# A change to a kernel

A Trainium2 kernel in raw Bass. Each change is traced through the code before it is run; then its result is given, and at the end why.

## The inputs

From the reference program:

~~~python
D_MODEL = 1024
BATCH = 1
SEQ = 256
DEPTH = 1
EPS = 1e-6
HG_HEADS = 8
HG_KDIM = 128
HG_VDIM = 128
HG_CHUNK = 64
HG_WIDTH_K = HG_HEADS * HG_KDIM
HG_WIDTH_V = HG_HEADS * HG_VDIM
MLA_HEADS = 8
MLA_Q_RANK = 384
MLA_KV_RANK = 256
MLA_NOPE = 128
MLA_ROPE = 64
MLA_VDIM = 128
MLA_QK_DIM = MLA_NOPE + MLA_ROPE
ROPE_THETA = 10000.0
Q_BLOCK = 128
N_BRANCH = 2
IN_SPLITS = (HG_WIDTH_K, HG_WIDTH_K, HG_WIDTH_V, HG_WIDTH_V, MLA_Q_RANK, MLA_KV_RANK, MLA_ROPE, D_MODEL, D_MODEL)
IN_COLS = sum(IN_SPLITS)
N_GROUPS = 8
EXPERTS_PER_GROUP = 8
N_EXPERTS = N_GROUPS * EXPERTS_PER_GROUP
TOP_K_IN_GROUP = 2
EXPERT_FF = 512
MOE_BLOCK = 128
HEAD_DIM = 64
MOBA_HEADS = 8
MOBA_BLOCK = 256
MOBA_TOPK = 3
MOBA_Q_CHUNK = 8
DSA_HEADS = 8
DSA_TOPK = 256
DSA_Q_CHUNK = 16
IDX_HEADS = 8
IDX_DIM = 64
MEM_LEN = 256
X_HEADS = 4
X_HEAD_DIM = 128
RMS_EPS = 1e-6
N_BRANCH_2 = 3
MOBA_W = MOBA_HEADS * HEAD_DIM
DSA_W = DSA_HEADS * HEAD_DIM
X_W = X_HEADS * X_HEAD_DIM
NEG_INF = -jnp.inf
def setup_inputs(seed=0):
    out = dict(first_inputs(seed))
    for name, value in second_inputs(seed + 1).items():
        if name != "x":
            out[name + "_2"] = value
    return out
def setup_inputs(seed=0):
    import zlib
    import numpy as np
    out = dict(_drawn_inputs(seed))
    spreads = {}
    factors = {'hg_out_norm_w': 3.606,
     'mla_q_norm_w': 8.0,
     'mla_kv_norm_w': 6.854,
     'router_group_b': 3.869,
     'router_expert_b': 8.0,
     'g_in_2': 5.936,
     'b_merge_2': 8.0,
     'g_mem_2': 8.0}
    for name, (base, spread) in spreads.items():
        noise = np.random.default_rng([zlib.crc32(name.encode()), seed]).standard_normal(out[name].shape)
        drawn = base * np.exp(spread * noise) if base else spread * noise
        out[name] = __import__('jax').numpy.asarray(drawn.astype(out[name].dtype))
    for name, factor in factors.items():
        out[name] = (out[name] * factor).astype(out[name].dtype)
    return out
~~~

## The kernel

This version passes the check below. Parts that the changes do not touch are left out, as marked.

~~~python
from contextlib import ExitStack
import numpy as np
import concourse.bass as bass
from concourse import mybir
F32 = mybir.dt.float32
F32R = mybir.dt.float32r
I32 = mybir.dt.int32
U32 = mybir.dt.uint32
ALU = mybir.AluOpType
ACT = mybir.ActivationFunctionType
AX = mybir.AxisListType
P = 128
S = 256
NT = S // P
D = 1024
KC = D // P
# ... lines 17 to 21 left out
SLOT = 4096
# ... lines 23 to 32 left out
SEL = 128
TOPK = 64
LEVELS = [1, 2, 4, 8, 16, 32, 64]
C_ID, C_EPS, C_VEC, C_CAUS, C_TRI = 0, 128, 136, 336, 464
# ... lines 37 to 42 left out
V_ATT, V_FFN, V_IN2, V_MEM, V_HGN, V_LB0, V_LB1, V_LB, V_OML, V_QN, V_KVN, V_BM, V_FIN, V_MID = (
    0, 8, 16, 24, 32, 40, 48, 56, 64, 72, 75, 80, 104, 112)
def shape_constants():
# ... lines 46 to 52 left out
    for n, b in enumerate(LEVELS[:NSMALL - 1]):
        pair = (r // (2 * b) == q // (2 * b)) & (r % (2 * b) < b) & (q % (2 * b) >= b)
# ... lines 55 to 174 left out
    before = {"hv1": "cl", "cl": "hg0", "hg0": "hg1", "hg1": "ga0", "ga0": "ga1", "ga1": "gb0", "gb0": "gb1"}
# ... lines 176 to 307 left out
    for name, arg, _ in PLAN:
# ... lines 309 to 318 left out
def count_uses():
    n = dict.fromkeys(("P0", "P1", "A", "B"), 0)
    turn = 0
    for name, arg, regions in PLAN:
        use = {}
# ... lines 324 to 337 left out
NC_G = len(CHUNKS_G)
PAIRS = GROUPS // 2
def build(nc, ins, out):
    with ExitStack() as ctx:
        def sb(name, shape, dt=F32):
            return ctx.enter_context(nc.sbuf_tensor(name, shape, dt))
        def sem(name):
            return ctx.enter_context(nc.semaphore(name))
        ring = sb("ring", [P, SLOTS, SLOT])
        X = sb("X", [P, NT, D])
# ... lines 348 to 350 left out
        vec, rbias = consts[:, C_VEC:C_VEC + 128], consts[:, C_VEC + 128:C_CAUS]
        spare = sb("spare", [P, SLOT])
        early = sb("early", [P, 2048])
        rope1 = early[:, 1792:2048].rearrange("p (a n) -> p a n", a=4)
# ... lines 355 to 358 left out
        def area(a, *shape, off=0):
            n = int(np.prod(shape))
            ap = arena[:, a * 2048 + off:a * 2048 + off + n]
            if len(shape) == 1:
                return ap
            names = "abcd"[:len(shape)]
            kw = {names[i]: shape[i] for i in range(len(shape))}
            return ap.rearrange(f"p ({' '.join(names)}) -> p {' '.join(names)}", **kw)
# ... lines 367 to 372 left out
        for b in LEVELS[1:]:
            totals[b] = area(1, HH * S // b, off=HH * S - 2 * (HH * S // b))
# ... lines 375 to 377 left out
        cT = early[:, 0:1280].rearrange("p (a n) -> p a n", a=5)
        kpe2 = early[:, 1280:1536].rearrange("p (t n) -> p t n", t=NT)
        kpeT = early[:, 1536:1792]
        qn, kn, vm = area(0, HH, S), area(1, HH, S), area(3, NT, D)
        qpe, qpeT = area(5, NT, 512), area(5, 4, S, off=1024)
# ... lines 383 to 385 left out
        att_w, xw = area(8, 8, off=2040), area(9, KC, 2 * S)
        xT_raw = xw[:, :, 0:S]
        xjunk = area(0, NT, D)
        ones, root_diag, root_row = area(1, P), area(1, NT, P, off=P), area(1, S, off=3 * P)
# ... lines 390 to 392 left out
        xs = [area(10, KC, SEL, off=1024 * i) for i in range(2)]
        gs, hid, hidT = area(11, FF), area(11, FF, off=512), area(11, 4, P, off=1024)
        selTs = area(11, S, off=1536)
        ysb = area(13, D)
        fifth = area(13, 2, 1024)
        x_squares = area(13, 4, 512)
        selA = area(12, NT, EG, CAP, off=1088)
        selW = area(12, NT, EG, CAP, off=1344)
        L = area(12, NT, 72)
        lrow = area(12, NT, 8, off=256)
        PAD = NEXP + EG
        masked, marked = area(12, NT, NEXP, off=1600), area(12, NT, NEXP, off=1728)
# ... lines 405 to 411 stand in the diff
        xT_mid, junk, junk2 = area(10, KC, S), area(12, NT, D), area(2, NT, D)
        mid_ones, mid_diag, mid_row = area(11, P), area(11, NT, P, off=P), area(11, S, off=3 * P)
        qkT = {"iq": area(2, 4, S), "dq": area(2, 4, S, off=1024), "dk": area(3, 4, S),
               "mq": area(3, 4, S, off=1024), "mk": area(4, 4, S)}
        ikT = area(4, S, off=1024)
        ikr = area(4, NT, P, off=1280)
        iw = area(4, NT, 8, off=1536)
        dv, mv = area(5, NT, 512), area(5, NT, 512, off=1024)
        soft_2, prT_2 = area(6, 2, 1024), area(7, 2, 8, P)
        xqT, xkT = area(8, 4, S), area(13, 4, S, off=1024)
        xva, xvb = (a.rearrange("p (t n) -> p t n", t=NT) for a in (rt_sb[:, 0:512], spare[:, 0:512]))
        ropeA, ropeB = area(9, NT, 512, off=1024), area(13, NT, 512)
        relu_s = area(8, 2, 512, off=1024)
        sg = {"mg": area(10, 4, S), "dg": area(10, 4, S, off=1024), "xg": area(11, 4, S)}
# ... lines 426 to 431 left out
        h_sums["y"] = [area(13, 4, P, off=1536), area(10, 4, P), area(13, 4, P, off=1024), area(10, 4, P, off=512)]
# ... lines 433 to 435 left out
        w_5, w_7, w_8 = ([area(a, 4, 256, off=1024 * i) for i in range(2)] for a in (5, 7, 8))
        first_sums = {n: (w_spare, w_5)[i % 2] for i, n in enumerate(FIRST[:-6])}
        first_sums |= {"wa0": w_7, "wa1": w_8, "wb0": w_7, "wb1": w_8}
        first_sums |= {"wo0": [area(11, 4, 256, off=1024), area(13, 4, 256)],
                       "wo1": [area(10, 4, 256, off=1024), area(11, 4, 256, off=1024)]}
        w_sums = [[x.rearrange("p (k n) -> p k n", k=4) for x in t] for t in
                  ((spare[:, 2560:3584], area(9, 1024), area(11, 1024, off=1024)),
# ... lines 443 to 446 left out
        kept_1, kept_2 = (score[:, 0:256], dmask[:, 0:256]), (early[:, 0:256], early[:, 256:512])
        wa_out = area(5, 4, S)
        wrow, wrow_f = consts[:, C_LEV:C_LEV + D], area(8, D, off=1024)
        ps = {"P0": ctx.enter_context(nc.psum_tensor("psP0", [P, 1024], F32)),
              "P1": ctx.enter_context(nc.psum_tensor("psP1", [P, 1024], F32)),
              "A": ctx.enter_context(nc.psum_tensor("psA", [P, 1024], F32)),
              "B": ctx.enter_context(nc.psum_tensor("psB", [P, 1024], F32))}
# ... lines 454 to 468 left out
        squares, roots = sem("squares"), sem("roots")
# ... lines 470 to 479 left out
        rt_max, rt_exp, rt_mask = sem("rt_max"), sem("rt_exp"), sem("rt_mask")
        rt_max2, rt_exp2 = sem("rt_max2"), sem("rt_exp2")
        rounds_ready = sem("rounds_ready")
        chunk_in = [sem(f"chunk_in_{i}") for i in range(4)]
        part_in = sem("part_in")
# ... lines 485 to 490 stand in the diff
        counted = sem("counted")
        xh_made, xh_copied = sem("xh_made"), sem("xh_copied")
        sel_ready, pos_step = sem("sel_ready"), sem("pos_step")
        selW_ready, selT_full, selT_copied = sem("selW_ready"), sem("selT_full"), sem("selT_copied")
        gathered, xs_ready = sem("gathered"), sem("xs_ready")
# ... lines 496 to 512 left out
        def wait_full(e, key, region=None):
            for r, n in USE[key].items():
                if region in (None, r):
                    e.wait_ge(full[r], n)
        def wait_empty(e, key, region=None):
# ... lines 518 to 524 left out
        def may_fill(e, key, region=None):
# ... lines 526 to 528 left out
        def bc(ap, shape, axis):
            return ap.unsqueeze(axis).broadcast_to(shape)
# ... lines 531 to 534 left out
        def unit_ap(name):
            slot, _, _, (_, _, _, cols, kc) = unit_at[name]
            return ring[:, slot, 0:kc * cols].rearrange("p (k n) -> p k n", k=kc)
# ... lines 538 to 574 left out
        def chunk_of(c):
            return held[c % 4], chunk_in[c % 4]
        SCATTER = [(0, 0, 0), (0, 1, 512), (1, 0, 0), (1, 1, 512)]
        def moe_tensor(pe):
            zG, zU = ps["P0"][:, 0:512], ps["P0"][:, 512:1024]
            zY, zA, zH, zS = ps["P1"], ps["A"], ps["B"][:, 0:512], ps["B"][:, 512:768]
            def gather(first=0, to=KC):
                for k in range(first, to):
                    for t in range(NT):
                        mm = pe.matmul(zA[:, k * P:(k + 1) * P], xnf[:, t, k * P:(k + 1) * P],
# ... lines 585 to 592 stand in the diff
                else:
# ... lines 594 to 606 stand in the diff
                one = consts[:, C_ONE:C_ONE + P]
                for _ in range(n):
                    pe.matmul(ps["B"][:, 768:896], one, one, start=True, stop=True)
            def weights(pair, c, f, j):
                if isinstance(pair, int) and pair == 0 and c == 4 and f == 0 and j < 2:
                    return fifth[:, j]
                return held[c % 4][:, f, j]
            def down(pair, c, half, last=False):
                by_columns = held[c % 4][:, 1].rearrange("p e n -> p (e n)").rearrange("p (h e n) -> p h e n", h=2, e=EG)
                if not last:
                    if isinstance(pair, int) and pair == 0 and c == 4:
                        pe.wait_ge(refill_in, 32)
                    wait_chunk(pair, c)
                elif half == 0:
                    ones_product(4)
                    wait_chunk(pair, c, True)
                for f in range(2):
# ... lines 624 to 628 left out
                    for cols in range(2):
                        if halves and last and cols == 0:
                            pe.wait_ge(third_in, 16)
                        if halves and last and cols == 1:
                            ones_product(3)
                            wait_chunk(pair, c, True)
                        for j in range(EG):
                            mm = pe.matmul(zY[j * CAP:(j + 1) * CAP, cols * 512:(cols + 1) * 512],
                                           hidT[:, 2 * half + f, j * CAP:(j + 1) * CAP],
                                           by_columns[:, cols, j] if halves else
                                           weights(pair, c, f, j)[:, cols * 512:(cols + 1) * 512],
                                           start=(half == 0 and f == 0), stop=(half == 1 and f == 1))
                        if half == 1 and f == 1 and cols == 0:
                            mm.then_inc(y_half, 1)
                mm.then_inc(used, 1)
            def scatter(parts, none=False):
                rows = xnf[:, 0, :] if none else ysb
                for n in parts:
                    t, half, c = SCATTER[n]
                    pe.matmul(zA[:, c:c + 512], selTs[:, t * P:(t + 1) * P],
                              rows[:, half * 512:(half + 1) * 512], start=True, stop=True).then_inc(scattered, 1)
# ... lines 650 to 656 stand in the diff
            def memory_keys(o):
                pe.wait_ge(xk_copied, o) if o else pe.wait_ge(xk_in, 16)
                for k in range(KC):
                    mm = pe.matmul(ps["B"][:, 768:1024], wxk[:, k, o * P:(o + 1) * P], memT[:, k, :],
                                   start=(k == 0), stop=(k == KC - 1))
                mm.then_inc(xk_made, 1)
            def memory_values(t):
                pe.wait_ge(xv_copied, t) if t else pe.wait_ge(xvb_in, 16)
                for k in range(KC):
                    mm = pe.matmul(ps["B"][:, 768:1024], memT[:, k, t * P:(t + 1) * P], wxvb[:, k],
# ... lines 667 to 675 stand in the diff
                for u in range(2):
                    last = end and u == 1
# ... lines 678 to 684 stand in the diff
                    pe.wait_ge(y_copied, it * 2 + 1)
                    pe.wait_ge(selT_copied, it + 1)
                    scatter((0, 1), peeled and it == 0)
                    up(pair, c + 1, zG, xs[u], 1, end)
                    if keys:
                        memory_keys(2 * it - 2)
# ... lines 691 to 693 left out
                    up(pair, c + 2, zU, xs[u], 0, end)
                    if peeled and it == 0:
                        second_head()
                    pe.wait_ge(added, it * 4 + 2)
                    scatter((2, 3), peeled and it == 0)
                    up(pair, c + 3, zU, xs[u], 1, end)
# ... lines 700 to 705 left out
                    gather()
                    if peeled and it == 0:
# ... lines 708 to 721 left out
                    down(pair, c + 4, 0, last)
                    down(pair, c + 5, 1, last)
            wait_empty(pe, ("root_row", "mem"))
            wait_empty(pe, ("rank", 0))
            wait_empty(pe, ("proj", "xva"))
# ... lines 727 to 732 left out
            pe.wait_ge(xs_ready, last * 2 + 2)
# ... lines 734 to 754 left out
        def moe_scalar(act):
# ... lines 756 to 764 left out
            def one_group(it, keys=False, values=False, first=False):
# ... lines 766 to 772 left out
                if first:
                    act.wait_ge(xh_made, 1)
                    act.activation(xva[:, :, P:2 * P], ps["B"][:, 768:1024].rearrange("p (t n) -> p t n", t=NT),
# ... lines 776 to 796 left out
        def route(dve, link, tt):
            iota8 = consts[:, C_IOTA8:C_IOTA8 + 8]
            rev8 = consts[:, C_REV8:C_REV8 + 8]
            other = area(12, NT, 8, off=320)
            place = area(12, NT, 8, off=384)
            rev2 = bc(rev8, [P, NT, 8], 1)
# ... lines 803 to 810 left out
            link(tt(other, rev2, bc(first, [P, NT, 8], 2), ALU.not_equal))
            link(dve.scalar_tensor_tensor(out=masked.rearrange("p t (g e) -> p t g e", g=8), in0=bc(other, [P, NT, 8, 8], 3),
# ... lines 813 to 837 left out
        def weigh(dve, link, tt):
            one0 = area(12, NT, NEXP, off=1856)
# ... lines 840 to 851 left out
                link(dve.scalar_tensor_tensor(out=W[:, t, 0:NEXP], in0=marked[:, t, :], scalar=small[:, 218 + t:219 + t],
                                              in1=one0[:, t, :], op0=ALU.mult, op1=ALU.add))
            link(dve.tensor_copy(W[:, :, NEXP:PAD], W[:, :, 0:EG]))
            link(dve.tensor_scalar(pos[:, :, NEXP:PAD], pos[:, :, 0:EG], -float(CAP), None, ALU.add))
        def select(dve, tt, columns):
            iota = consts[:, C_IOTA:C_IOTA + CAP].unsqueeze(1).unsqueeze(1).broadcast_to([P, NT, EG, CAP])
# ... lines 858 to 878 stand in the diff
                    for u in range(2):
                        it = dve.snap((r * PAIRS + q) * 2 + u)
                        first = q * (2 * EG) + u * EG
                        add(it, 0, 1)
                        dve.wait_ge(sel_ready, it + 1)
                        w4 = W[:, :, bass.ds(first, EG)].unsqueeze(3).broadcast_to([P, NT, EG, CAP])
# ... lines 885 to 892 left out
                        rows(it + 1, xs[1 - u])
# ... lines 894 to 897 left out
            def add_last(n):
                t, half, _ = SCATTER[n]
                dve.wait_ge(scattered, last * 4 + (n + 1))
                dst = X[:, t, half * 512:(half + 1) * 512]
                tt(dst, dst, ps["AB"[t]][:, half * 512:half * 512 + 512], ALU.add).then_inc(added, 1)
            def rows_copy(t):
                r = "AB"[t]
                wait_full(dve, ("norm", "mid"), r)
                tt(xT_mid[:, 4:KC, t * P:(t + 1) * P], ps[r][:, 512:1024].rearrange("p (k n) -> p k n", k=4),
                   bc(vec[:, V_MID + 4:V_MID + KC], [P, 4, P], 2), ALU.mult).then_inc(empty[r], 1)
# ... lines 908 to 918 left out
        def _(sp):
            for n in range(4):
                lo, hi = (0 if n == 0 else 8 + 1024 * n), 8 + 1024 * (n + 1)
                sp.dma_start(first_sb[:, lo:hi], ins[f"first{n}"]).then_inc(xT_in[n], 16)
            sp.dma_start(ring[:, 0, 0:SLOT // 2], ins["u_hf0"]).then_inc(landed[0], 16)
            sp.dma_start(consts[:, 0:C_CAUS], ins["consts"][:, 0:C_CAUS]).then_inc(consts_in, 16)
            for t in range(NT):
                sp.dma_start(X[:, t, :], ins["x"][0][t * P:(t + 1) * P, :]).then_inc(x_in[t], 16)
            def load(units, n):
                name, tensor, c0, cols, kc = units[n]
# ... lines 929 to 935 left out
                dst = ring[:, slot, 0:kc * cols].rearrange("p (k n) -> p k n", k=kc)
                src = ins[f"u_{name}"].rearrange("p (k n) -> p k n", k=kc)
                sp.dma_start(dst, src).then_inc(land, 16)
            for n in range(1, len(UNITS_1)):
                if n == 2:
                    sp.dma_start(consts[:, C_CAUS:NLOADED], ins["consts"][:, C_CAUS:]).then_inc(masks_in, 16)
                if UNITS_1[n][0] == "wb0":
                    wait_full(sp, ("cnorm", 0))
                    sp.wait_ge(roped, 1)
                    sp.dma_start(mem[:, :, :], ins["mem_2"][0].rearrange("(t p) d -> p t d", p=P)).then_inc(mem_in, 16)
                if UNITS_1[n][0] == "wo1":
                    wait_full(sp, ("scores", 2))
                    sp.dma_start(memT.rearrange("p k s -> p (k s)"), ins["memT"]).then_inc(memT_in, 16)
                    sp.dma_start(wxvb, ins["u_xvb"].rearrange("p (k n) -> p k n", k=KC)).then_inc(xvb_in, 16)
                    sp.dma_start(wrow, ins["final_norm_w"].unsqueeze(0).broadcast_to([P, D])).then_inc(row_in, 16)
                load(UNITS_1, n)
                if UNITS_1[n][0] == "wa1":
                    sp.wait_ge(spread, 1)
                    sp.dma_start(rtw[:, :, 0:8], ins["router_group_w"][0].rearrange("(k p) n -> p k n", p=P)).then_inc(rt_in, 16)
                    sp.dma_start(rtw[:, :, 8:72], ins["router_expert_w"][0].rearrange("(k p) n -> p k n", p=P)).then_inc(rt_in, 16)
                    wait_full(sp, ("proj", "gb1"))
                    sp.dma_start(wxk, ins["u_xk"].rearrange("p (k n) -> p k n", k=KC)).then_inc(xk_in, 16)
            def before_chunk(c):
# ... lines 959 to 969 stand in the diff
                    if c == 4:
                        sp.wait_ge(half_used, 1)
                        sp.dma_start(dst[:, SLOT // 2:SLOT], src[:, SLOT // 2:SLOT]).then_inc(refill_in, 16)
# ... lines 973 to 988 stand in the diff
                    sp.wait_ge(used, r * (GROUPS * NC_G) + q * (2 * NC_G) + (c - 2))
                    sp.dma_start(both[c // 2 % 2], source(q * NC_G + c // 2)).then_inc(chunk_in[c % 4], 16)
            def last_pair(r):
                q = PAIRS - 1
                pair_loads(r, q, 8)
                for c in range(8, 2 * NC_G):
                    src, dst = source(q * NC_G + c // 2)[:, c % 2 * 2 * SLOT:(c % 2 + 1) * 2 * SLOT], chunk(c)
                    sp.wait_ge(used, r * (GROUPS * NC_G) + q * (2 * NC_G) + (c - 3))
                    if c < 2 * NC_G - 1:
                        sp.dma_start(dst, src).then_inc(chunk_in[c % 4], 16)
                    else:
                        at = SLOT + SLOT // 2
                        sp.dma_start(dst[:, 0:SLOT], src[:, 0:SLOT]).then_inc(part_in, 16)
                        sp.dma_start(dst[:, SLOT:at], src[:, SLOT:at]).then_inc(third_in, 16)
                        sp.dma_start(dst[:, at:], src[:, at:]).then_inc(chunk_in[c % 4], 16)
# ... lines 1004 to 1014 left out
            for n in range(len(UNITS_2)):
                if n < SLOTS_2:
                    sp.wait_ge(used, rounds * (GROUPS * NC_G) - (1 if n < 2 else 0))
                if UNITS_2[n][0] == "um":
                    sp.wait_ge(index_added, 6)
                    sp.dma_start(wrow_f, ins["g_final_2"].unsqueeze(0).broadcast_to([P, D])).then_inc(row_in, 16)
# ... lines 1021 to 1027 left out
        def _(pool):
# ... lines 1029 to 1031 left out
            wait_full(pool, ("proj", "xva"))
            pool.memset(selTs, 0.0).then_inc(no_rows, 1)
        @block.tensor
        def _(pe):
            def transposes(key, src_of, region, n, done=True):
# ... lines 1037 to 1055 left out
            def rows_out(cols):
                return lambda z: [z[:, t * 512:t * 512 + cols] for t in range(NT)]
            def feats_out(z):
                return [z[:, c * S:(c + 1) * S] for c in range(4)]
            def feature_major(key, name, src, kc=8, c0=0, stride=P):
                w = unit_ap(STEP_UNIT.get(name, name))
                proj(key, name, lambda o, k: w[:, k, c0 + o * stride:c0 + o * stride + P],
                     lambda o, k: src[:, k, :], kc, feats_out)
            def token_major(key, name, src, kc=8, w=None, cols=512):
                w = unit_ap(name) if w is None else w
                proj(key, name, lambda o, k: src[:, k, o * P:(o + 1) * P],
                     lambda o, k: w[:, k], kc, rows_out(cols))
# ... lines 1068 to 1143 left out
            for name, arg, _ in PLAN:
# ... lines 1145 to 1160 left out
                elif name == "proj" and arg == "wo1":
                    wait_unit(pe, arg)
                    def first_columns():
                        wait_empty(pe, ("proj", "wo0"))
                        for t, r in enumerate("AB"):
                            transposes(("xT", 0), lambda i, t=t: X[:, t, i * P:(i + 1) * P], r, 4)
                    seven_out(key, arg, "y", ("proj", "wb0"), ("proj", "wb1"), first_columns)
                    pe.wait_ge(x_sum, 1)
                    may_fill(pe, ("xT", 1), "A")
                    for i in range(4, KC):
                        tr = pe.transpose(ps["A"][:, i * P:(i + 1) * P], X[:, 0, i * P:(i + 1) * P], ident)
                    tr.then_inc(full["A"], 1)
                elif name == "proj" and arg == "rt":
# ... lines 1174 to 1183 left out
                    wait_empty(pe, ("proj", "wo1"))
# ... lines 1185 to 1193 left out
                elif name == "proj":
                    unit = STEP_UNIT.get(arg, arg)
                    if arg == "xva":
                        pe.wait_ge(xva_in, 16)
# ... lines 1198 to 1201 left out
                    if arg == "wo0":
                        seven_out(key, arg, "y", ("proj", "wb0"), ("proj", "wb1"))
                        continue
                    if arg == "w20":
                        seven_out(key, arg, "z", ("proj", "ux0"), ("proj", "ux1"))
                        continue
                    if arg in FAST:
# ... lines 1209 to 1215 left out
                        continue
                    if arg == "hf0":
                        r = region_of(key)
                        dsts, w = feats_out(ps[r]), ring[:, 0, 0:SLOT // 2].rearrange("p (k n) -> p k n", k=KC)
# ... lines 1220 to 1239 left out
                    elif arg in ("hv0", "hv1", "hg0", "hg1", "cl"):
                        token_major(key, arg, hT)
                    elif arg == "ch":
                        token_major(key, arg, hT, cols=192)
# ... lines 1244 to 1247 left out
                    elif arg in ("uq0p", "uq1p"):
                        w = ring[:, unit_at[unit][0], 0:3 * 768].rearrange("p (k h c) -> p k h c", k=3, h=4)[:, :, :, P:192]
                        token_major(key, arg, cT, kc=3, w=w, cols=256)
                    elif arg in ("kn0", "kn1"):
                        feature_major(key, arg, cT[:, 3:5, :], kc=2, c0=512 * int(arg[2]))
                    elif arg in ("vm0", "vm1"):
                        i = int(arg[2])
                        token_major(key, arg, cT[:, 3:5, :], kc=2, w=unit_ap(unit)[:, :, 512 * i:512 * i + 512])
# ... lines 1256 to 1259 left out
                    elif arg in ("wb0", "wb1"):
# ... lines 1261 to 1263 left out
                    elif arg in ("iq", "dq", "dk", "dv", "mq", "mk", "mv"):
                        if arg == "iq" and upto:
                            pe.wait_ge(raw_copied, upto // 8 + upto // 12)
                            wait_empty(pe, ("norm", "mid"), "A" if upto == 8 else "B")
                        if arg == "dq":
                            wait_empty(pe, ("root_row", "mid"))
                        token_major(key, arg, xT_mid if arg == "iq" else hT)
                    elif arg == "ikw":
                        token_major(key, arg, xT_mid, cols=72)
                    elif arg in ("xq", "mg", "dg", "xg") or arg[:2] == "gl":
# ... lines 1274 to 1280 stand in the diff
                        if arg[2] == "0":
                            wait_empty(pe, ("pv", last))
                        feature_major(key, arg, sg[kind], kc=4, c0=512 * int(arg[2]))
                    elif arg == "w21":
                        wait_empty(pe, ("proj", "ux1"))
                        if upto is None:
                            w = unit_ap(arg)
                            wait_empty(pe, ("scores", 10))
                            for c, z in ((0, ps["A"][:, 0:256]), (256, ps[region_of(key)][:, 512:768])):
# ... lines 1290 to 1293 left out
                        else:
                            token_major(key, arg, gl[0])
                elif name == "level":
# ... lines 1297 to 1312 left out
                    else:
                        may_fill(pe, key)
                        for h in range(HH):
                            mm = pe.matmul(ps["A"][:, h * P:(h + 1) * P], k[:, h, 0:P], q[:, h, P:S],
                                           start=True, stop=True)
                        mm.then_inc(full["A"], 1)
# ... lines 1319 to 1322 left out
                elif name == "hg_out":
# ... lines 1324 to 1328 left out
                    for t, r in enumerate("AB"):
                        may_fill(pe, key, r)
                        for h in range(HH):
                            dst = ps[r][:, h * P:(h + 1) * P]
                            if t:
                                pe.matmul(dst, hattn[:, 2, h, :], hv[:, 0, h * P:(h + 1) * P], start=True, stop=False)
                            mm = pe.matmul(dst, hattn[:, t, h, :], hv[:, t, h * P:(h + 1) * P], start=(t == 0), stop=True)
# ... lines 1336 to 1369 left out
                elif name == "scores":
# ... lines 1371 to 1384 left out
                    for n, (i, hl) in enumerate(pairs):
# ... lines 1386 to 1390 left out
                        dst = ps["A"][:, i * nk:(i + 1) * nk]
# ... lines 1392 to 1400 left out
                    mm.then_inc(full["A"], 1)
# ... lines 1402 to 1405 left out
                elif name == "pv":
# ... lines 1407 to 1415 left out
                    if arg == 9:
                        wait_empty(pe, ("proj", "xva"))
# ... lines 1418 to 1425 left out
                    for i, hl, b in order:
                        h = h0 + hl
                        if kind in ("mla", "cross"):
                            v = vm[:, b, h * P:(h + 1) * P] if kind == "mla" else (xva, xvb)[h // 2][:, b, h % 2 * P:(h % 2 + 1) * P]
                            dst = ps["B"][:, hl * P:(hl + 1) * P]
                        else:
                            v = (dv if kind == "dsa" else mv)[:, b, h * 64:(h + 1) * 64]
                            dst = ps["B"][64 * (h % 2):64 * (h % 2) + 64, (hl // 2) * P:(hl // 2 + 1) * P]
# ... lines 1434 to 1448 left out
        def _(act):
# ... lines 1450 to 1454 left out
            act.dma_start(ints[:, 0:2], ins["places"][:, :]).then_inc(pos_in, 16)
# ... lines 1456 to 1462 left out
            def evac_copy(key, dst, region=None, view=None, func=ACT.Copy, **kw):
                r = region or region_of(key)
                act.wait_ge(full[r], USE[key][r])
                act.activation(dst, view(ps[r]), func, **kw).then_inc(empty[r], 1)
            four = lambda z: z[:, :].rearrange("p (c n) -> p c n", c=4)
            rows = lambda z: z[:, :].rearrange("p (t n) -> p t n", t=2)
            for name, arg, _ in PLAN:
                key = (name, arg)
                if name == "norm" and arg != "mid":
                    if arg == "x":
# ... lines 1473 to 1481 left out
                        act.activation(vec[:, V_LB:V_LB + 8], vec[:, V_LB:V_LB + 8], ACT.Sigmoid).then_inc(lb_sig, 1)
# ... lines 1483 to 1486 left out
                elif name == "xT":
                    if arg == 0:
                        act.activation(small[:, 236:237], eps, ACT.Sqrt)
                        wait_empty(act, ("proj", "wo0"))
# ... lines 1491 to 1500 left out
                    else:
                        wait_empty(act, ("proj", "wo1"))
                        act.activation(x_squares[:, 3], X[:, 1, 512:D], ACT.Square,
                                       accum_out=small[:, 231:232]).then_inc(squares, 1)
# ... lines 1505 to 1703 left out
        def _(dve):
# ... lines 1705 to 1709 left out
            def tt(o, a, b, op):
                return dve.tensor_tensor(o, a, b, op)
# ... lines 1712 to 1717 left out
            rows = lambda z: z[:, :].rearrange("p (t n) -> p t n", t=2)
            def into_T(key, dst, wcol):
                for t, r in enumerate("AB"):
                    dve.wait_ge(full[r], USE[key][r])
                    tt(dst[:, :, t * P:(t + 1) * P], ps[r][:, :].rearrange("p (k n) -> p k n", k=KC),
                       bc(vec[:, wcol:wcol + KC], [P, KC, P], 2), ALU.mult).then_inc(empty[r], 1)
# ... lines 1724 to 1842 left out
            for name, arg, _ in PLAN:
                key = (name, arg)
                if name == "norm" and arg == "x":
# ... lines 1846 to 1856 left out
                    tt(vec[:, V_LB:V_LB + 8], vec[:, V_LB0:V_LB0 + 8], vec[:, V_LB1:V_LB1 + 8], ALU.subtract).then_inc(lb_diff, 1)
                    tt(vec[:, V_MID:V_MID + 8], vec[:, V_IN2:V_IN2 + 8], vec[:, V_FIN:V_FIN + 8], ALU.mult)
                elif name == "root_row":
# ... lines 1860 to 1863 left out
                    if arg == "mem":
                        dve.wait_ge(mem_weighed, 1)
                        tt(memT, memT, bc(row, [P, KC, S], 1), ALU.mult).then_inc(empty[r], 1)
# ... lines 1867 to 1873 left out
                    if arg == "x":
                        half = KC // 2
                        tt(hT[:, 0:half, :], raw[:, 0:half, :], bc(row, [P, half, S], 1), ALU.mult).then_inc(hT_half, 1)
                        tt(hT[:, half:KC, :], raw[:, half:KC, :], bc(row, [P, half, S], 1), ALU.mult).then_inc(empty[r], 1)
                    else:
                        tt(hT[:, :, :], raw[:, :, :], bc(row, [P, KC, S], 1), ALU.mult).then_inc(empty[r], 1)
# ... lines 1880 to 1883 left out
                elif name == "halves" and arg in ("y", "z"):
                    s1, s2, _, s4 = h_sums[arg]
                    n, h = 4 * HALVES.index(arg), Y if arg == "y" else gl[0]
                    wait_empty(dve, ("proj", "wb1" if arg == "y" else "ux1"))
# ... lines 1888 to 1912 left out
                elif name == "proj" and arg == "hf0":
                    wait_full(dve, key)
                    r = region_of(key)
                    tt(pre[:, 0:4, :], four(ps[r]), bc(root_row, [P, 4, S], 1), ALU.mult).then_inc(empty[r], 1)
# ... lines 1917 to 1945 left out
                elif name == "mnorm":
                    dve.wait_ge(memT_in, 16)
                    dve.memset(mid_ones, 1.0)
                    tt(memT, memT, bc(vec[:, V_MEM:V_MEM + KC], [P, KC, S], 2), ALU.mult).then_inc(mem_weighed, 1)
# ... lines 1950 to 2089 left out
                elif name == "cnorm":
# ... lines 2091 to 2095 left out
                    for t, r in enumerate("AB"):
                        dve.wait_ge(full[r], USE[key][r])
                        tt(cT[:, :, t * P:(t + 1) * P], ps[r][:, 0:640].rearrange("p (k n) -> p k n", k=5),
                           bc(vec[:, V_QN:V_QN + 5], [P, 5, P], 2), ALU.mult).then_inc(empty[r], 1)
                elif name == "hg_out":
# ... lines 2101 to 2108 left out
                    for t, r in enumerate("AB"):
                        o3 = hgo[:, t, :].rearrange("p (h n) -> p h n", h=HH)
                        tt(o3, ps[r][:, :].rearrange("p (h n) -> p h n", h=HH),
                           bc(small[:, 144 + 8 * t:152 + 8 * t], [P, HH, P], 2), ALU.mult).then_inc(empty[r], 1)
# ... lines 2113 to 2115 left out
                elif name == "hg_outT":
                    for t, r in enumerate("AB"):
                        dve.wait_ge(full[r], USE[key][r])
                        dve.tensor_scalar(oaT[:, :, t * P:(t + 1) * P], ps[r][:, :].rearrange("p (k n) -> p k n", k=KC),
                                          vec[:, V_HGN:V_HGN + 1], None, ALU.mult).then_inc(empty[r], 1)
                elif name == "index":
                    t, h0, nh = (0, 4 * arg, 4) if arg < 2 else (1, 2 * (arg - 2), 2)
                    nk = P * (t + 1)
                    dst = score[:, 0:P] if t == 0 else score[:, P:384]
                    wait_empty(dve, key)
                    for i in range(nh):
                        bank, at = index_at(i, nk)
                        src = relu_s[:, arg % 2, 256 * bank + at:256 * bank + at + nk]
# ... lines 2129 to 2150 left out
                elif name == "soft":
# ... lines 2152 to 2174 left out
                    x.then_inc(empty["A"], 1)
                    dve.wait_ge(empty["A"], USE["scores", g]["A"])
                    link(dve.tensor_reduce(rsum, s3, AX.X, ALU.max))
                    dve.tensor_scalar(nmax, rsum, -1.0, None, ALU.mult).then_inc(sm_max, 1)
                elif name == "normal":
# ... lines 2180 to 2186 left out
                    tt(s3, s3, bc(rsum, [P, nh, nk], 2), ALU.mult).then_inc(probs, 1)
# ... lines 2188 to 2206 left out
                elif name == "xT":
                    if arg == 0:
                        dve.wait_ge(rt_in, 32)
                        tt(rtw, rtw, bc(vec[:, V_FFN:V_FFN + KC], [P, KC, 72], 2), ALU.mult).then_inc(rt_scaled, 1)
                    elif arg == 2:
                        wait_full(dve, key)
                        dve.tensor_copy(hT[:, 4:KC, P:S], ps["B"][:, 512:1024].rearrange("p (k n) -> p k n", k=4)).then_inc(empty["B"], 1)
                        dve.wait_ge(squares, 1)
# ... lines 2215 to 2240 left out
def laid_out(inputs):
    given = {name: np.ascontiguousarray(inputs[name]) for name in _AS_THEY_ARE}
    for name, tensor, c0, cols, kc in UNITS_1 + UNITS_2 + UNITS_MEM:
# ... lines 2244 to 2279 left out
    for c, (which, half) in enumerate(CHUNKS_G):
        w = np.asarray(inputs[f"expert_{which}"])[0]
        rows = 2 if which == "w2" else 4
# ... lines 2283 to 2289 left out
def kernel(**inputs):
# ... lines 2291 to 2293 left out
    arrays, ins = {}, {}
    for name, a in laid_out(inputs).items():
        arrays[f"in_{name}"] = a
        ins[name] = nc.dram_tensor(f"in_{name}", a.shape, mybir.dt.from_np(a.dtype), kind="ExternalInput").ap()
# ... lines 2298 to 2301 left out
~~~

## The check

Each version is built for the chip and then run in the instruction-level simulator with its race detector on. The run must end, and the outputs must be finite and agree with the reference within bounds. A version can fail by a data race, a semaphore race, a deadlock, NaN or inf, wrong values, a read of memory that it has not written, or a refusal by the build. The simulator fills memory that was never written with NaN and refuses most reads of bytes that still belong to an earlier tile.

## Change 1, to the kernel above

~~~diff
--- before.py
+++ after.py
@@ -405,7 +405,7 @@
         top8, pairs = (small[:, o:o + 16].rearrange("p (t n) -> p t n", t=NT) for o in (160, 176))
         M, W, pos = area(12, NT, NEXP, off=512), area(12, NT, PAD, off=640), area(12, NT, PAD, off=776)
         memT = area(1, KC, S)
-        wxva, wxvb = area(10, 2, KC, P), early[:, :].rearrange("p (k n) -> p k n", k=KC)
+        wxva, wxvh, wxvb = area(10, KC, P), area(10, KC, P, off=1024), early[:, :].rearrange("p (k n) -> p k n", k=KC)
         wxk = spare[:, :].rearrange("p (k n) -> p k n", k=KC)
         mem = area(13, NT, D)
         xm, xo = area(0, NT, D), area(5, NT, D)
@@ -485,6 +485,7 @@
         third_in, half_used, refill_in = sem("third_in"), sem("half_used"), sem("refill_in")
         used, y_half = sem("used"), sem("y_half")
         raw_half, raw_copied = sem("raw_half"), sem("raw_copied")
+        xvh_in, slot_in, gathered_first, xs_first = (sem(n) for n in ("xvh_in", "slot_in", "gathered_first", "xs_first"))
         xva_in, xvb_in, xv_made, xv_copied = sem("xva_in"), sem("xvb_in"), sem("xv_made"), sem("xv_copied")
         rt_in, xk_in, xk_made, xk_copied = sem("rt_in"), sem("xk_in"), sem("xk_made"), sem("xk_copied")
         rt_scaled, ffn_sums, tokens_ready = sem("rt_scaled"), sem("ffn_sums"), sem("tokens_ready")
@@ -585,8 +586,12 @@
                                        selA[:, t].rearrange("p j c -> p (j c)"), start=(t == 0), stop=(t == NT - 1))
                     if k % 4 == 3:
                         mm.then_inc(gathered, 1)
+                    elif to == 2:
+                        mm.then_inc(gathered_first, 1)
             def wait_chunk(pair, c, end=False):
                 if c % 2 and (isinstance(pair, int) and pair == 0):
+                    if c == 3:
+                        pe.wait_ge(slot_in, 16)
                     pe.wait_ge(chunk_in[c % 4], 16 * (c // 4 + 1))
                 elif c % 2 and end and c >= 8:
                     pe.wait_ge(chunk_in[c % 4], 64)
@@ -594,13 +599,17 @@
                     pe.wait_ge(chunk_in[(c - c % 2) % 4], pair * 48 + 16 * (c // 4 + 1))
             def up(pair, c, z, x, half, end=False):
                 wait_chunk(pair, c, end)
+                initial = isinstance(pair, int) and pair == 0 and c == 0
                 for k in range(4):
+                    if initial and k == 2:
+                        pe.wait_ge(xs_ready, 1)
                     for j in range(EG):
                         mm = pe.matmul(z[j * CAP:(j + 1) * CAP, :], x[:, 4 * half + k, j * CAP:(j + 1) * CAP],
                                        held[c % 4][:, k // 2, j, (k % 2) * 512:(k % 2 + 1) * 512],
                                        start=(half == 0 and k == 0), stop=(half == 1 and k == 3))
-                    if isinstance(pair, int) and pair == 0 and c == 0 and k == 1:
+                    if initial and k == 1:
                         mm.then_inc(half_used, 1)
+                        gather(2, 4)
                         gather(6, KC)
                 mm.then_inc(used, 1)
             def ones_product(n):
@@ -650,7 +659,8 @@
             wait_empty(pe, ("proj", "rt"))
             pe.wait_ge(tokens_ready, 1)
             pe.wait_ge(sel_ready, 1)
-            gather(0, 6)
+            gather(0, 2)
+            gather(4, 6)
             pe.wait_ge(rounds_ready, 1)
             rounds = pe.value_load(ints[0:1, 2:3], min_val=0, max_val=S // CAP - 1) + 1
             pe.wait_ge(no_rows, 1)
@@ -667,9 +677,10 @@
                                    start=(k == 0), stop=(k == KC - 1))
                 mm.then_inc(xv_made, 1)
             def second_head():
+                pe.wait_ge(xvh_in, 16)
                 for t in range(NT):
                     for k in range(KC):
-                        mm = pe.matmul(ps["B"][:, 768 + t * P:768 + (t + 1) * P], memT[:, k, t * P:(t + 1) * P], wxva[:, 1, k],
+                        mm = pe.matmul(ps["B"][:, 768 + t * P:768 + (t + 1) * P], memT[:, k, t * P:(t + 1) * P], wxvh[:, k],
                                        start=(k == 0), stop=(k == KC - 1))
                 mm.then_inc(xh_made, 1)
             def two_groups(pair, peeled=False, end=False):
@@ -678,7 +689,10 @@
                     it = 2 * pair + u if peeled else pe.snap(pair * 2 + u)
                     keys, values = peeled and it in (1, 2), peeled and it == 3
                     c = NC_G * u
-                    pe.wait_ge(xs_ready, it * 2 + 1)
+                    if peeled and it == 0:
+                        pe.wait_ge(xs_first, 1)
+                    else:
+                        pe.wait_ge(xs_ready, it * 2 + 1)
                     pe.wait_ge(gate_read, it + 1)
                     up(pair, c, zG, xs[u], 0, end)
                     pe.wait_ge(xs_ready, it * 2 + 2)
@@ -858,21 +872,25 @@
             p4 = pos[:, :, columns].unsqueeze(3).broadcast_to([P, NT, EG, CAP])
             tt(selA, iota, p4, ALU.is_equal).then_inc(sel_ready, 1)
         def experts(dve, link, tt):
+            dve.wait_ge(gathered_first, 1)
+            tt(xs[0][:, 0:2, :], ps["A"][:, 0:256].rearrange("p (k n) -> p k n", k=2),
+               bc(vec[:, V_FFN:V_FFN + 2], [P, 2, SEL], 2), ALU.mult).then_inc(xs_first, 1)
             dve.wait_ge(rounds_ready, 1)
             rounds = dve.value_load(ints[0:1, 2:3], min_val=0, max_val=S // CAP - 1) + 1
             one_up(dve, "dve")
-            def rows(it, x):
+            def rows(it, x, done=0):
                 for h in range(2):
+                    k0, k1 = max(4 * h, done), 4 * h + 4
                     dve.wait_ge(gathered, it * 2 + (h + 1))
-                    tt(x[:, 4 * h:4 * h + 4, :], ps["A"][:, 512 * h:512 * h + 512].rearrange("p (k n) -> p k n", k=4),
-                       bc(vec[:, V_FFN + 4 * h:V_FFN + 4 * h + 4], [P, 4, SEL], 2), ALU.mult).then_inc(xs_ready, 1)
+                    tt(x[:, k0:k1, :], ps["A"][:, P * k0:P * k1].rearrange("p (k n) -> p k n", k=k1 - k0),
+                       bc(vec[:, V_FFN + k0:V_FFN + k1], [P, k1 - k0, SEL], 2), ALU.mult).then_inc(xs_ready, 1)
             def add(it, *parts):
                 for n in parts:
                     t, half, c = SCATTER[n]
                     dve.wait_ge(scattered, it * 4 + (n + 1))
                     dst = X[:, t, half * 512:(half + 1) * 512]
                     tt(dst, dst, ps["A"][:, c:c + 512], ALU.add).then_inc(added, 1)
-            rows(0, xs[0])
+            rows(0, xs[0], done=2)
             weigh(dve, link, tt)
             with dve.Fori(0, rounds) as r:
                 with dve.Fori(0, PAIRS) as q:
@@ -959,11 +977,22 @@
                 if c < 2:
                     wait_empty(sp, ("proj", ("wa1", "wb1")[c]))
                 else:
-                    wait_full(sp, ("proj", {2: "wb1", 3: "wo1"}[c]))
+                    wait_full(sp, ("proj", "wb1"))
             def chunk(c):
                 return held[c % 4].rearrange("p a e n -> p (a e n)")
             def source(m):
                 return ins["experts"][m] if isinstance(m, int) else ins["experts"][bass.ds(m, 1)].rearrange("a p n -> p (a n)")
+            def initial_slots():
+                src, dst = source(1)[:, 2 * SLOT:4 * SLOT], chunk(3)
+                xva = ins["u_xva"].rearrange("p (h k n) -> p h k n", h=2, k=KC)
+                wait_full(sp, ("proj", "wo0"))
+                sp.dma_start(dst[:, 0:SLOT // 2], src[:, 0:SLOT // 2]).then_inc(slot_in, 16)
+                wait_full(sp, ("proj", "wo1"))
+                sp.dma_start(wxva, xva[:, 0]).then_inc(xva_in, 16)
+                sp.dma_start(dst[:, SLOT // 2:], src[:, SLOT // 2:]).then_inc(chunk_in[3], 16)
+                sp.dma_start(wxvh, xva[:, 1]).then_inc(xvh_in, 16)
+                sp.wait_ge(squares, 1)
+                sp.dma_start(fifth.rearrange("p e n -> p (e n)"), source(2)[:, 0:SLOT // 2]).then_inc(refill_in, 16)
             def first_pair():
                 for c in range(2 * NC_G):
                     src, dst = source(c // 2)[:, c % 2 * 2 * SLOT:(c % 2 + 1) * 2 * SLOT], chunk(c)
@@ -973,16 +1002,14 @@
                         sp.wait_ge(used, 1)
                         sp.dma_start(dst[:, SLOT:], src[:, SLOT:]).then_inc(chunk_in[0], 16)
                         continue
-                    if c < 4:
+                    if c == 3:
+                        initial_slots()
+                        continue
+                    if c < 3:
                         before_chunk(c)
-                        if c == 3:
-                            sp.dma_start(wxva, ins["u_xva"].rearrange("p (h k n) -> p h k n", h=2, k=KC)).then_inc(xva_in, 16)
                     else:
                         sp.wait_ge(used, c - 3)
                     sp.dma_start(dst, src).then_inc(chunk_in[c % 4], 16)
-                    if c == 3:
-                        sp.wait_ge(squares, 1)
-                        sp.dma_start(fifth.rearrange("p e n -> p (e n)"), source(2)[:, 0:SLOT // 2]).then_inc(refill_in, 16)
             both = [arena[:, 2 * 2048:10 * 2048], ring[:, :, :].rearrange("p a n -> p (a n)")]
             def pair_loads(r, q, to=2 * NC_G):
                 for c in range(0, to, 2):
@@ -1274,7 +1301,7 @@
                         feature_major(key, arg, hT)
                     elif arg == "xva":
                         wait_empty(pe, ("root_row", "mem"))
-                        token_major(key, arg, memT, w=wxva[:, 0], cols=P)
+                        token_major(key, arg, memT, w=wxva, cols=P)
                     elif arg[0] == "u":
                         kind = {"m": "mg", "d": "dg", "x": "xg"}[arg[1]]
                         last = {"m": 8, "d": 5, "x": 10}[arg[1]]
~~~

### Trace

1. The diff, hunk by hunk.
 - `wxva` becomes area 10, columns 0 to 1023; new `wxvh` takes columns 1024 to 2047.
 - New semaphores are `xvh_in`, `slot_in`, `gathered_first` and `xs_first`.
 - `gather` gains an increment of `gathered_first` when `to == 2`.
 - `wait_chunk` gains a wait on `slot_in` for c == 3.
 - `up` waits for `xs_ready` 1 before k == 2 and issues `gather(2, 4)` after k == 1.
 - The head of `moe_tensor` issues `gather(0, 2)` and `gather(4, 6)` in place of `gather(0, 6)`.
 - `second_head` waits on `xvh_in` and reads `wxvh`.
 - The first group waits on `xs_first` in place of `xs_ready`.
 - `experts` writes `xs[0][:, 0:2]` early from PSUM A, columns 0 to 255; `rows` gains `done`.
 - `before_chunk`, `initial_slots` and `first_pair` split the chunk 3 load and the `wxva` load.
 - The `xva` projection reads `wxva` without the index.

2. Weights for the memory values. The old tensor had `[2, KC, P]`, and its index 0 was columns 0 to 1023, so `wxva` and `wxvh` name the same bytes as before. `sp.dma_start(wxva, xva[:, 0]).then_inc(xva_in, 16)` fills the first, and the projection still waits on `xva_in` 16. `xvh_in` 16 is awaited before the matmuls that read `wxvh`. Both loads sit behind `wait_full(sp, ("proj", "wo1"))`, the former guard, so the `wo1` sums in area 10 are covered as they were. This closes.

3. Chunk 3. `chunk(3)` is 8192 columns. The first 2048 arrive under `slot_in`, and the other 6144 under `chunk_in[3]`. PE asks for both: `slot_in` 16 and `chunk_in[3]` 16*(3//4+1) = 16. Only one increment of 16 goes to `chunk_in[3]`, so the counts at c = 7 (32) and c = 11 (48) stand. Can the first 2048 columns overwrite a live unit, since the guard is now `wo0`? `pair_loads` places chunks 2 and 3 over the whole ring, which puts chunk 3 on its upper half. The lines that give `unit_at` its slots are left out, so it is not printed whether `wo0` or `wo1` owns those columns. No fault is counted here.

4. Refill. `fifth` still waits for `squares` 1 and adds 16 to `refill_in`; the c == 4 branch adds the second 16 after `half_used`. The need is 32, as before. SP waits for `wo0`, `wo1`, then `squares`, none of which depends on expert work, so no cycle appears.

5. The `gather` loop by hand for `gather(0, 2)`. The `if` and the `elif` stand at the level of `for t`, hence run once for each k.
 - k = 0: two matmuls, t = 0 and 1, write `zA[:, 0:128]`. 0 % 4 is not 3 and `to == 2`, so `mm.then_inc(gathered_first, 1)` brings the value to 1.
 - k = 1: two matmuls write `zA[:, 128:256]`. The same branch brings the value to 2.
 `gather(4, 6)` has to = 6 and k = 4, 5, so it increments nothing. `gather(2, 4)` has k = 3 giving `gathered` 1, and `gather(6, KC)` has k = 7 giving 2. The totals for `gathered` stay right.

6. The reader. The DVE code is `dve.wait_ge(gathered_first, 1)` followed by a `tensor_tensor` over `ps["A"][:, 0:256]`. Value 1 is reached when the k = 0 matmul ends. Does that also prove k = 1 complete? No: the k = 1 pair is issued after it, and the Trainium skill's TensorE page says matmuls start and complete in program order. The first increment therefore says nothing about the two later matmuls. The DVE reads columns 128 to 255 while PE may still write them.

7. Could another order hold the DVE back? Before this wait the DVE's relevant signal is its own `sel_ready`, which PE requires before any gather. `rounds_ready` is awaited by the DVE only after the new read. PE waits for `xs_first` only after both gathers. No printed wait stands between the k = 1 matmul and the new read. Columns 0 to 255 are bytes 0 to 1023 of each partition, all in the first 2 KiB bank of A. The Trainium skill's PSUM page states that a TensorE write with a VectorE read on one bank and quadrant at the same time is a collision, whatever the columns. Even the finished k = 0 columns are therefore unsafe to read then.

8. Remaining order in the first group. The first group waits on `xs_first` 1 before `up`, which reads `xs[0][:, 0:2]` for k = 0 and 1, the slices the early instruction writes. `gather(2, 4)` then writes columns 256 to 511 of that bank, after the early DVE read has completed through `xs_first`. Its `start=True` clears bits only, and k = 0 and 1 have finished accumulating and been copied. `rows(0, xs[0], done=2)` has h = 0 with k0 = 2, k1 = 4, PSUM columns 256 to 511, behind `gathered` 1; h = 1 is 4 to 8, columns 512 to 1023, behind `gathered` 2. PE waits for `xs_ready` 1 before its k = 2. The gathers at k == 1 precede that wait, so there is no cycle.

9. Do early writes of `xs[0]` hit the `wxva` bytes still in use? The `xva` projection precedes the gathers on PE, and matmuls complete in order, so even `gathered_first` 1 proves it read. `mm` in `up` is not rebound by the nested `gather`, whose `mm` is local, so `used` is still attached to the last product. `rows(it + 1, ...)` has done = 0 and yields the former slices.

10. Weighing. The slot question of step 3 rests on unseen lines. Steps 5 to 7 give a fault on printed lines: two increments for one two-tile read, with the wait met by the first. The forecast is that the race detector reports the k = 1 matmul against the DVE read of `ps["A"]`, before any value is compared.

Verdict before the run: it fails with a data race (chance of passing: 4 in 100).

### Result

The version failed with a data race.

~~~text
PsumBankConflict: PSUM bank conflict (core 0): DVE READ(psA) and the earlier PE WRITE(psA) both use PSUM bank 4, partitions 0-31, and nothing orders them: the earlier instruction is PE instruction #1561 and engine DVE is only synchronized with PE instructions through #1559.
Prior Instruction I-2251 :  PE Matmult out=[dt.float32@psA_set+128:[[1024, 128], [1, 128]]] in=[dt.float32@arena_set+25792:[[28672, 128], [1, 128]], dt.float32@arena_set+1152:[[28672, 128], [1, 128]]] start_tensor_calc=False stop_tensor_calc=True tile_size=(128, 128) tile_position=(0, 0)  update:S[gathered_first]++1
Current Instruction I-6332 : DVE TensorTensor wait:S[gathered_first]>=1 out=[dt.float32@arena_set+20480:[[28672, 128], [1, 256]]] in=[dt.float32@psA_set:[[1024, 128], [1, 256]], dt.float32@consts_sb_set+144:[[1952, 128], [1, 2], [0, 128]]] op=AluOpType.mult  update:S[xs_first]++1
~~~

## Trying a fix

Steps 5 to 7 found this: PE #1561 writes `psA` from +128, while DVE I-6332, released by `gathered_first` >= 1, reads 256 columns and knows PE only through #1559. `elif to == 2` must signal only after k = 1, so the repair belongs at the increment.

~~~diff
--- before.py
+++ after.py
@@ -587,5 +587,5 @@
                     if k % 4 == 3:
                         mm.then_inc(gathered, 1)
-                    elif to == 2:
+                    elif to == 2 and k == 1:
                         mm.then_inc(gathered_first, 1)
             def wait_chunk(pair, c, end=False):
~~~

The only increment of `gathered_first` now belongs to the last matmul of `gather(0, 2)`, so the existing wait for 1 covers both column blocks. `gather(4, 6)` uses the other bank, and `gather(2, 4)` follows `xs_first`; the `gathered` counts are unchanged. The remaining risk is the early load of chunk 3's first 2048 columns behind `wo0`, because the ring slots rest on left-out lines. A hidden fault there is possible but less likely than a pass. Chance of passing: 87 in 100.

The patched version passed the check.

The passing run confirms that one increment, after k = 1, orders the early read of `ps["A"]` behind the whole of `gather(0, 2)`. The patch cures the fault and gives up no part of the change; the early copy into `xs[0]` stays. The forecast's doubt about chunk 3 rested on left-out lines, and no race showed there. The patched version was not run on a chip.

## Why change 1 failed

A wait for at least a count is met by the first increment that reaches it, and the Trainium skill's PSUM page asks for ordering by bank and quadrant. Before the change the first read of this bank waited for `gathered`, whose first increment comes only at k = 3, after all the gathers into the bank.

A chip could be harmed too: if the two accesses overlap in time they collide and the reader mostly gets wrong data, and the unfinished columns 128 to 255 could also be read early.

The trace in hindsight. Steps 5 to 7 decided it, and they hold: two increments, a wait met by the first, and a read of both column tiles. Step 3 rested on left-out lines for the ring slots behind `wait_full(sp, ("proj", "wo0"))`; the patched version keeps that guard, and the check found no fault there.

To carry over. When an increment inside a loop is selected by a call's bound and not by the loop index, count its firings over the loop and find the one that meets the wait. Then look for later writes to what the waiter reads or, in PSUM, to the same bank and quadrant.
